# A change to a kernel

A Trainium2 kernel in raw Bass. Each change is traced through the code before it is run; then its result is given, and at the end why.

## The inputs

From the reference program:

~~~python
D_MODEL = 1024
BATCH = 1
SEQ = 512
DEPTH = 1
CHUNK = 64
EPS = 1e-6
MLA_HEADS = 8
MLA_Q_RANK = 384
MLA_KV_RANK = 256
MLA_NOPE = 64
MLA_ROPE = 32
MLA_V = 64
MLA_QK = MLA_NOPE + MLA_ROPE
ROPE_THETA = 10000.0
Q_BLOCK = 128
RWKV_HEADS = 8
RWKV_HEAD = 64
RWKV_DIM = RWKV_HEADS * RWKV_HEAD
W_LORA = 64
A_LORA = 64
G_LORA = 128
LN_X_EPS = 64e-5
MIX_WIDTH = MLA_HEADS * MLA_V + RWKV_DIM
MLA_COLS = MLA_Q_RANK + MLA_KV_RANK + MLA_ROPE
RWKV_COLS = 3 * RWKV_DIM + W_LORA + A_LORA + G_LORA
IN_COLS = MLA_COLS + RWKV_COLS
MLA_SPLITS = (MLA_Q_RANK, MLA_Q_RANK + MLA_KV_RANK)
RWKV_SPLITS = (RWKV_DIM, 2 * RWKV_DIM, 3 * RWKV_DIM, 3 * RWKV_DIM + W_LORA, 3 * RWKV_DIM + W_LORA + A_LORA)
PEER_HEADS = 8
N_KEYS = 128
N_EXPERTS = N_KEYS * N_KEYS
PEER_DQ = 256
PEER_DHALF = PEER_DQ // 2
PEER_TOPK = 16
TOK_BLOCK = 128
CONV_CH = D_MODEL // 2
CONV_K = 31
CONV_GROUPS = 8
POOL_CH = D_MODEL // 2
POOL_WINDOWS = (2, 4, 8, 16)
N_POOL_GROUPS = len(POOL_WINDOWS)
FFN_K = 3
def setup_inputs(seed=0):
    out = dict(first_inputs(seed))
    for name, value in second_inputs(seed + 1).items():
        if name != "x":
            out[name + "_2"] = value
    return out
def setup_inputs(seed=0):
    import zlib
    import numpy as np
    out = dict(_drawn_inputs(seed))
    spreads = {}
    factors = {'g_cq': 2.83,
     'g_qnorm': 2.874,
     'g_knorm': 3.053,
     'g_attn_out': 9.706,
     'w2': 2.963,
     'a0': 2.846,
     'ln_x_w': 14.013,
     'ln_x_b': 13.756,
     'g_ffn': 8.037,
     'b_ada_2': 8.0,
     'b_dw_a_2': 8.0,
     'ln_a_g_2': 200.0,
     'ln_a_b_2': 200.0,
     'pool_scale_2': 164.107,
     'ln1_b_2': 2.854,
     'b_dw_f_2': 27.502,
     'ln2_b_2': 2.831}
    for name, (base, spread) in spreads.items():
        noise = np.random.default_rng([zlib.crc32(name.encode()), seed]).standard_normal(out[name].shape)
        drawn = base * np.exp(spread * noise) if base else spread * noise
        out[name] = __import__('jax').numpy.asarray(drawn.astype(out[name].dtype))
    for name, factor in factors.items():
        out[name] = (out[name] * factor).astype(out[name].dtype)
    return out
~~~

## The kernel

This version passes the check below. Parts that the changes do not touch are left out, as marked.

~~~python
from contextlib import ExitStack
import numpy as np
import concourse.bass as bass
from concourse import mybir
ALU = mybir.AluOpType
ACT = mybir.ActivationFunctionType
F32 = mybir.dt.float32
I32 = mybir.dt.int32
U32 = mybir.dt.uint32
AX = mybir.AxisListType.X
P = 128
S = 512
NT = S // P
D = 1024
KD = D // P
# ... lines 16 to 20 left out
DR = 32
HALF = DR // 2
QR = 384
KVR = 256
MLA_COLS = QR + KVR + DR
# ... lines 26 to 29 left out
LEVELS = 7
NK = 128
# ... lines 32 to 54 stand in the diff
]
FIRST_A, FIRST_D = {}, {}
_a = _d = 0
for _name, _na, _nd in JOBS:
    FIRST_A[_name], FIRST_D[_name] = _a, _d
# ... lines 60 to 64 left out
def unit_job(u):
    return FIRST_A["att"] + u + sum(pr_after(v) is not None for v in range(u))
def pr_job(m):
    if m < PR_EARLY:
# ... lines 69 to 80 stand in the diff
    for name, w in items:
# ... lines 82 to 88 stand in the diff
        ("r_k", 4), ("c", 8), ("b_mod", 32), ("w_conv", 4 * CONV_K), ("b_conv", 4), ("ln_a_g", 4),
        ("ln_a_b", 4), ("pool_scale", 8), ("w_ff", 44 * 3), ("b_ff", 44)]
VEC, NVEC = _cols(VECS)
ROW1, NROW1 = _cols([("g_q", DQK), ("g_k", DQK), ("g_attn", RD), ("ln_x_w", RD), ("ln_x_b", RD)])
ROW2, NROW2 = _cols([("b_g1", D), ("b_g2", D), ("ln1_g", D), ("ln1_b", D), ("ln2_g", D), ("ln2_b", D)])
def constants():
    c = np.zeros((P, NCONST), np.float32)
    def put(name, v):
        a, b = CONST[name]
        c[:, a:b] = v
# ... lines 99 to 104 stand in the diff
    lev = [np.concatenate([m[0:64, 0:64], m[64:128, 64:128]], 0) for m in lev]
    put("level", np.pad(np.concatenate(lev, 1), ((0, 0), (0, LEVELS * P - 64 * len(lev)))))
    put("strict", i < j)
# ... lines 108 to 117 left out
def build(nc, x, pos, cst, vec, row1, gffn, row2, w_in, w_uq, w_uk, w_uv, lora, w_o, w_pq, keys, uv,
          w_ada, w_in2, w_pw, w_pool, w_out, w_up, w_down, out):
    with ExitStack() as ctx:
        def sb(name, shape, dt=F32):
            return ctx.enter_context(nc.sbuf_tensor(name, shape, dt))
        X = sb("X", [P, NT, D])
        HN = sb("HN", [P, NT, D])
        HT = sb("HT", [P, KD, S])
        WR = sb("WR", [P, NWR, CH])
# ... lines 127 to 129 left out
        RW = sb("RW", [P, 2048])
# ... lines 131 to 133 left out
        def cc(name):
            return C[:, CONST[name][0]:CONST[name][1]]
# ... lines 136 to 140 left out
        def ar(a, n, *dims):
            v = AR[:, a:a + n]
            if len(dims) == 1:
                return v.rearrange("p (a b) -> p a b", a=dims[0])
            if len(dims) == 2:
                return v.rearrange("p (a b c) -> p a b c", a=dims[0], b=dims[1])
            return v
        ident = cc("ident")
# ... lines 149 to 159 left out
                 "sscan", "Lm", "ffgelu", "var", "rstd"]
# ... lines 161 to 167 stand in the diff
            n[name] += 1
            ins.then_inc(s[name], 1)
        QK = ar(0, 6144).rearrange("p (t g d) -> p t g d", t=NT, g=2 * H)
# ... lines 171 to 177 left out
        SG, CS, AT, KK, GT, E1, E2 = (ar(2048 * i, 2048, 4) for i in range(4, 11))
# ... lines 179 to 186 left out
        def XT(h):
            a = 512 * BY_HALF.index(h)
            return WR[:, 0, a:a + 512]
        MATS = [ar(4096, 3072).rearrange("p (m h n) -> p m h n", m=3, h=H),
                ar(18432, 3072).rearrange("p (m h n) -> p m h n", m=3, h=H)]
# ... lines 192 to 199 stand in the diff
        def y0(k):
            return HT[:, 4 + k // 2, P + P * (k % 2):2 * P + P * (k % 2)]
# ... lines 202 to 253 left out
        GEL = small(RING)
        csil2 = small(8)
# ... lines 256 to 262 stand in the diff
        col_chunk(w_in, 0, 512, "a", FIRST_A["pm"] + 3)
        col_chunk(w_in, 512, 160, "d", FIRST_D["pm"] + 3)
        col_chunk(w_uq, 0, 768, "d", FIRST_D["q"] + 3, 3)
# ... lines 266 to 284 stand in the diff
            col_chunk(w_in2, 512 * i, 512, ch, (FIRST_A if ch == "a" else FIRST_D)["in2"] + j)
        chunks.append((4096, w_pw.rearrange("(k p) n -> p k n", p=P), 4, "d", FIRST_D["pw"] + 7))
# ... lines 287 to 295 left out
        EARLIER = [[j for j in range(i) if SLOTS[j] == SLOTS[i]] for i in range(len(chunks))]
        s_down = ctx.enter_context(nc.semaphore("down_chunk"))
# ... lines 298 to 304 stand in the diff
        assert at == len(chunks)
        def chunk(pe, number, k=None):
            cols, _, kk, _, _ = chunks[number]
            pe.wait_ge(w_sem[SLOTS[number]], 16 * (len(EARLIER[number]) + 1))
            return HOME[SLOTS[number]][:, 0:cols].rearrange("p (k n) -> p k n", k=k or kk)
        block = ctx.enter_context(nc.Block())
        @block.sync
        def _(sp):
            for t in range(NT):
                sp.dma_start(X[:, t, :], x[P * t:P * t + P, :]).then_inc(s["in_x"], 16)
            sp.dma_start(C[:, :], cst).then_inc(s["in_const"], 16)
            sp.dma_start(V[:, :], vec).then_inc(s["in_const"], 16)
            sp.dma_start(RW[:, 0:NROW1], row1).then_inc(s["in_const"], 16)
            sp.dma_start(posi[:, :], pos).then_inc(s["in_const"], 16)
            def load(i):
                cols, src, k, _, _ = chunks[i]
                if EARLIER[i]:
                    _, _, _, chan, job = chunks[EARLIER[i][-1]]
                    if chan == "down":
# ... lines 324 to 330 stand in the diff
                dst = HOME[SLOTS[i]][:, 0:cols]
                if len(src.shape) == 3:
                    dst = dst.rearrange("p (k n) -> p k n", k=k)
# ... lines 334 to 340 stand in the diff
                    sp.wait_ge(s["row2free"], 1)
                    sp.dma_start(R2, row2).then_inc(s["in_row2"], 16)
            for t in range(NT):
                sp.wait_ge(s["fin"], t + 1)
                sp.dma_start(out[P * t:P * t + P, :], X[:, t, :]).then_inc(s["out_done"], 16)
            sp.wait_ge(s["out_done"], 16 * NT)
        @block.tensor
        def _(pe):
            cnt = {"a": 0, "d": 0}
            def bank(chan):
                j = cnt[chan]
                cnt[chan] += 1
                if j >= 4:
                    pe.wait_ge(s[chan + "_free"], j - 3)
                return (PA if chan == "a" else PD)[:, j % 4, :]
            def full(chan, ins):
                ins.then_inc(s[chan + "_full"], 1)
# ... lines 358 to 362 left out
            def product(chan, pairs, w=512, rows=P):
                b = bank(chan)[0:rows, 0:w]
                for i, (lhsT, rhs) in enumerate(pairs):
                    ins = nc.tensor.matmul(b, lhsT, rhs, start=(i == 0), stop=(i == len(pairs) - 1))
                full(chan, ins)
# ... lines 368 to 371 left out
            def turn(ready, count=1):
# ... lines 373 to 379 left out
            pe.wait_ge(s["d_free"], FIRST_D["pm"])
# ... lines 381 to 389 left out
            pe.wait_ge(s["d_free"], FIRST_D["q"])
# ... lines 391 to 407 left out
            pe.wait_ge(s["a_free"], FIRST_A["att"])
            pe.wait_ge(s["d_free"], FIRST_D["att"])
            units = [(t, h) for t in range(NT) for h in range(H)]
            for u in range(len(units) + 2):
# ... lines 412 to 423 left out
                if u >= 2:
                    t, h = units[u - 2]
                    pe.wait_ge(s["d_free"], FIRST_D["att"] + (1 if u == 2 else 2 * (u - 2)))
                    product("d", [(PT[:, (u - 2) % 2, P * j:P * j + P], VA[:, j, 64 * h:64 * h + 64])
                                  for j in range(t + 1)], 64)
                if pr_after(u) is not None:
# ... lines 430 to 446 stand in the diff
            for m in range(4):
                product("a", [(lw[0:64, P * m:P * m + P], LT[0:64, 2, :])])
            for m in range(4):
# ... lines 450 to 462 stand in the diff
                for m in range(4):
                    o = 8 * t + 2 * m
# ... lines 465 to 475 stand in the diff
                transposes("d", [AT[:, m, P * t:P * t + P] for m in range(4)])
            fa, fz, fd = FIRST_A["inv"], FIRST_A["invz"], FIRST_D["invz"]
# ... lines 478 to 486 left out
            def token_block(z, q, i, o):
                h = BY_HALF[2 * q + i // 4]
                hd, tok = 64 * (h % 2), P * (i % 4) + o
# ... lines 490 to 492 left out
            for q in range(4):
                half_blocks("a", lambda i, o: (token_block(AT, q, i, o), token_block(KK, q, i, o), o))
# ... lines 495 to 502 stand in the diff
                    if lev == 1:
# ... lines 504 to 541 left out
            for c in range(NT):
# ... lines 543 to 573 left out
                b = bank("a")
                for h, hv in heads:
# ... lines 576 to 584 stand in the diff
            for half in range(2):
                product("d", [(y0(k), w[half][:, k, :]) for k in range(KD)])
            turn_block("xn2", 0, "ad")
            pe.wait_ge(s["a_free"], FIRST_A["pq0"])
            pe.wait_ge(s["d_free"], FIRST_D["yT"])
# ... lines 590 to 606 stand in the diff
                turn_block("ycomb", t, "ad")
            pe.wait_ge(s["a_free"], FIRST_A["wo"])
            pe.wait_ge(s["d_free"], FIRST_D["wo"])
# ... lines 610 to 613 left out
                    turn_block("xn2", t - 1, "ad")
# ... lines 615 to 626 stand in the diff
                    if k == TURN_AT and t > 0:
                        turn_block("xn3", t - 1, "aa")
                    if k == ROWS_AT and t == NT - 1:
# ... lines 630 to 636 stand in the diff
                                               start=(k == 0), stop=(k == NSEL - 1))
                        if k == NSEL - 1:
# ... lines 639 to 644 stand in the diff
            pe.wait_ge(s["d_free"], FIRST_D["in2"])
# ... lines 646 to 670 left out
            pe.wait_ge(s["a_free"], FIRST_A["up"])
            pe.wait_ge(s["d_free"], FIRST_D["up"])
# ... lines 673 to 699 left out
        def _(act):
            A = nc.scalar.activation
            def take():
                j = n["a_free"]
                act.wait_ge(s["a_full"], j + 1)
                return PA[:, j % 4, :]
# ... lines 706 to 711 left out
            def turned_block(dst, t, k0, scale=None, bias=None):
                b = take()
                if scale is None:
                    tell(nc.scalar.copy(dst[:, k0:k0 + 4, P * t:P * t + P],
                                        b.rearrange("p (k n) -> p k n", k=4)), "a_free")
                    return
                for i in range(4):
                    k = k0 + i
                    tell(A(dst[:, k, P * t:P * t + P], b[:, P * i:P * i + P], ACT.Identity, scale=scale(k),
                           bias=bias(k)), "a_free" if i == 3 else "act")
# ... lines 722 to 758 left out
            for t in range(NT):
                for h in range(H):
# ... lines 761 to 763 left out
                    if u >= 2:
                        act.wait_ge(s["d_full"], FIRST_D["att"] + (1 if u == 2 else 2 * u - 4))
# ... lines 766 to 769 left out
                    if pr_after(u) is not None:
                        raw(pr_after(u))
# ... lines 772 to 780 stand in the diff
            for m in range(4):
                tell(A(SG[:, m, :], take(), ACT.Sigmoid, bias=vv("w0", m)), "a_free")
            for m in range(4):
# ... lines 784 to 794 stand in the diff
            act.wait_ge(s["d_full"], FIRST_D["tok"])
            tell(A(E1[:, :, :], CS[:, :, :], ACT.Exp, scale=-KAPPA), "rexp")
            tell(A(E2[:, :, :], CS[:, :, :], ACT.Exp, scale=KAPPA), "rexp")
            act.wait_ge(s["Lm"], 3)
# ... lines 799 to 814 stand in the diff
                    b = take()
                    if lev > 1:
                        act.wait_ge(s["d_full"], FIRST_D["invz"] + 4 + 8 * (lev - 2) + 2 * q + 2)
# ... lines 818 to 820 left out
            for c in range(NT):
                if c == NT - 1:
                    tell(nc.scalar.copy(y0_half(0), take().rearrange("p (a b n) -> p a b n", a=2, b=2)), "a_free")
                for i, dst in enumerate((FS[c % 2][:, 0, :], FS[c % 2][:, 1, :], HN[:, c, 512:1024])):
# ... lines 825 to 833 stand in the diff
            tell(nc.scalar.copy(HT[:, 4:8, 3 * P:4 * P], take().rearrange("p (k n) -> p k n", k=4)), "a_free")
# ... lines 835 to 841 left out
            for t in range(1, NT + 1):
                if t < NT:
# ... lines 844 to 855 stand in the diff
            def turned_both(t):
                for k0 in (0, 4):
                    turned_block(HT, t, k0, lambda k: modc[:, 8 + k:9 + k], lambda k: modc[:, k:k + 1])
# ... lines 859 to 865 stand in the diff
                    if t > 0 and k == TURN_AT + 2:
# ... lines 867 to 874 left out
                    act.wait_ge(s["dots"], turn_ + 1)
                    tell(A(GEL[:, j:j + 1], DOT[:, j:j + 1], ACT.Gelu), "gelu")
# ... lines 877 to 885 stand in the diff
                tell(A(SGA[:, m, :], take(), ACT.Sigmoid), "a_free")
# ... lines 887 to 918 left out
        def _(dve):
            tt, ts, stt = nc.vector.tensor_tensor, nc.vector.tensor_scalar, nc.vector.scalar_tensor_tensor
            ttr = nc.vector.tensor_tensor_reduce
            def take():
                j = n["d_free"]
                dve.wait_ge(s["d_full"], j + 1)
                return PD[:, j % 4, :]
# ... lines 926 to 939 left out
            def turned_block(dst, t, scale=None, bias=None):
                b = take()
                if scale is None:
                    tell(nc.vector.tensor_copy(dst[:, 4:8, P * t:P * t + P],
                                               b.rearrange("p (k n) -> p k n", k=4)), "d_free")
                    return
                for k in range(4, 8):
                    tell(ts(dst[:, k, P * t:P * t + P], b[:, P * (k - 4):P * (k - 4) + P], scale(k), bias(k),
                            ALU.mult, ALU.add), "d_free" if k == 7 else "dve")
# ... lines 949 to 996 left out
            dve.wait_ge(s["a_full"], FIRST_A["pm"])
            dve.wait_ge(s["d_full"], FIRST_D["pm"])
# ... lines 999 to 1048 left out
            def mix(m):
                dst = (RT, KT, VT, LT)[m // 4][:, m % 4, :]
                dve.wait_ge(s["a_free"], pr_job(m) + 1)
# ... lines 1052 to 1056 left out
            for u in range(len(units) + 2):
                if u < len(units):
                    t, h = units[u]
                    nk = P * (t + 1)
                    dve.wait_ge(s["a_full"], unit_job(u) + 1)
# ... lines 1062 to 1064 left out
                if 1 <= u <= len(units):
                    t, h = units[u - 1]
                    b = take()
                    if u >= 3:
                        dve.wait_ge(s["d_full"], FIRST_D["att"] + 2 * (u - 3) + 3)
# ... lines 1070 to 1094 left out
            dve.wait_ge(s["a_free"], FIRST_A["lora"] + 12)
# ... lines 1096 to 1107 left out
                    tell(nc.vector.tensor_tensor_scan(CS[:, m, sl], cc("ones"), SG[:, m, sl], 0.0,
                                                      ALU.mult, ALU.add), "dve")
# ... lines 1110 to 1173 left out
            def mask64(m_):
# ... lines 1175 to 1181 stand in the diff
                link(tt(blocks(XI[:, q, :]), blocks(b), mask64(LOW0), ALU.mult), "d_free")
# ... lines 1183 to 1188 left out
            for lev in range(1, LEVELS - 1):
                top = lev == LEVELS - 2
                for q in range(4):
# ... lines 1192 to 1201 left out
                    else:
# ... lines 1203 to 1206 left out
                        dve.wait_ge(s["a_full"], fz + 4 * (lev - 1) + q + 1)
# ... lines 1208 to 1218 left out
            def output_norm(t):
                dve.wait_ge(s["a_free"], chain_a(t) + 3)
# ... lines 1221 to 1227 stand in the diff
                link(nc.vector.tensor_reduce(st, h3(y), AX, ALU.add))
# ... lines 1229 to 1248 left out
            for c in range(NT):
                if c + 1 < NT:
                    matrices(c + 1)
                if c + 1 < NT:
# ... lines 1253 to 1255 left out
                    if c > 0:
                        dve.wait_ge(s["a_full"], chain_a(c - 1) + 3)
# ... lines 1258 to 1278 left out
            def projected(t):
                for half in range(2):
                    b = take()
                    xs = X[:, t, 512 * half:512 * half + 512]
                    link(tt(xs, xs, b, ALU.add), "d_free")
                rms_row("xn2", t, GF)
# ... lines 1285 to 1303 left out
            def select(t, step):
                c4 = CAND.rearrange("p (h a b) -> p h a b", h=H, a=TOPK)
                halves = s1v.rearrange("p (h q k) -> p h q k", h=H, q=2)
                pa_, pb_ = i1u[:, 0:128], i1u[:, 128:256]
                acc_ = [SS[t][:, 0:NSEL], SS[t][:, NSEL:2 * NSEL]]
                eq = CAND.rearrange("p (k a) -> p k a", k=NSEL)
                link()
                if step == 0:
                    dve.wait_ge(s["a_free"], FIRST_A["s0"] + 4 if t == 0 else FIRST_A["s"] + 4 * t)
                if step < 10:
                    top_sixteen(step % 5, s1v, i1u, SS[t], NK, 8 * (step // 5), 8 * (step // 5) + 8)
                elif step < 12:
                    for h in range(4 * (step - 10), 4 * (step - 10) + 4):
                        tell(tt(c4[:, h, :, :], halves[:, h, 0, :].unsqueeze(2).broadcast_to([P, TOPK, TOPK]),
                                halves[:, h, 1, :].unsqueeze(1).broadcast_to([P, TOPK, TOPK]), ALU.add), "dve")
                elif step < 22:
                    i = step - 12
                    top_sixteen(i % 5, tpv, tpu, CAND, TOPK * TOPK, 4 * (i // 5), 4 * (i // 5) + 4)
                elif step == 22:
                    g3 = GATE[:, t % 2, :].rearrange("p (h k) -> p h k", h=H)
                    p3 = tpv.rearrange("p (h k) -> p h k", h=H)
                    if t >= 2:
                        dve.wait_ge(s["diag"], NSEL * (t - 1))
                    tell(tt(g3, p3, p3[:, :, 0:1].broadcast_to([P, H, TOPK]), ALU.subtract), "topk")
                    link(nc.vector.tensor_copy(s1v[:, :], i1u[:, :]))
                    tell(ts(pa_, tpu[:, :], 4, None, ALU.logical_shift_right), "dve")
                    tell(ts(pb_, tpu[:, :], 15, None, ALU.bitwise_and), "dve")
                    dve.wait_ge(s["topk"], t + 1)
                elif step < 32:
                    q, i = divmod(step - 23, 4) if step < 31 else (1, 4)
                    if i == 0:
                        link(nc.vector.tensor_copy(tpv[:, :], (pa_, pb_)[q]))
                        tell(tt(eq, tpv.unsqueeze(2).broadcast_to([P, NSEL, TOPK]),
                                cc("iota").unsqueeze(1).broadcast_to([P, NSEL, TOPK]), ALU.is_equal), "dve")
                    elif i < 3:
                        for h in range(4 * (i - 1), 4 * (i - 1) + 4):
                            e3 = c4[:, h, :, :]
                            tell(tt(e3, e3, halves[:, h, q, :].unsqueeze(1).broadcast_to([P, TOPK, TOPK]), ALU.mult),
                                 "dve")
                    elif i == 3:
                        tell(nc.vector.tensor_reduce(acc_[q], eq, AX, ALU.add), "dve")
                    else:
                        link(stt(acc_[0], acc_[0], float(NK), acc_[1], ALU.mult, ALU.add))
                        link(nc.vector.tensor_copy(IDX[:, t % 2, :], acc_[0]), "idx")
# ... lines 1348 to 1366 left out
            def layer_step(step, t):
# ... lines 1368 to 1384 left out
                else:
# ... lines 1386 to 1396 stand in the diff
                link(ts(modc[:, o + 8:o + 16], modc[:, o + 8:o + 16], 1.0, None, ALU.add))
            gates(0)
            def added(t):
                for half in range(2):
                    b = take()
                    xs = X[:, t, 512 * half:512 * half + 512]
# ... lines 1403 to 1409 stand in the diff
                    if t > 0 and k in NORM_AT:
                        layer_step(NORM_AT.index(k), t - 1)
                    if t == NT - 1 and DIAG_AT <= k < DIAG_AT + 32 and k % 4 == 0:
                        for i in (2 * ((k - DIAG_AT) // 4), 2 * ((k - DIAG_AT) // 4) + 1):
# ... lines 1414 to 1426 stand in the diff
            layer_rows("xn3", NT - 1, X[:, NT - 1, :], HN[:, NT - 1, :])
# ... lines 1428 to 1449 left out
            dve.wait_ge(s["a_full"], FIRST_A["in2"])
# ... lines 1451 to 1459 left out
            for m, w in enumerate(POOL):
# ... lines 1461 to 1464 left out
                step = 1
# ... lines 1466 to 1512 left out
            for j in range(NF):
                for i in range(2):
# ... lines 1515 to 1517 left out
                    dve.wait_ge(s["a_free"], FIRST_A["up"] + 2 * j + i + 1)
# ... lines 1519 to 1535 left out
        def _(pool):
            for t in range(NT):
# ... lines 1538 to 1553 stand in the diff
    from concourse import mybir as _mybir
# ... lines 1555 to 1570 left out
    lora = _np.concatenate([_np.concatenate([f("w2")[0], f("a2")[0]], 0), f("g2")[0]], 1)
    keys = f("sub_keys")[0].transpose(3, 0, 1, 2).reshape(P, 16 * NK)
    uv = _np.concatenate([f("expert_u")[0], f("expert_v")[0]], 1)
# ... lines 1574 to 1592 left out
~~~

## The check

Each version is built for the chip and then run in the instruction-level simulator with its race detector on. The run must end, and the outputs must be finite and agree with the reference within bounds. A version can fail by a data race, a semaphore race, a deadlock, NaN or inf, wrong values, a read of memory that it has not written, or a refusal by the build. The simulator fills memory that was never written with NaN and refuses most reads of bytes that still belong to an earlier tile. The race detector takes semaphore waits and drains, with what follows from them, as order. Queue order serves between TensorE's matmuls and transposes, except in the row-tile case below; on another engine it does not order a compute instruction's write after an earlier compute instruction's read, whatever the distance. It also counts as data races, when nothing orders them, two engines on one PSUM bank and 32-partition quadrant, reads included; two matmuls from different row tiles of one tiling mode into one bank and quadrant; and two Pool instructions in which different Q7 cores both read or both write the same 16 partitions, the cores being counted from each operand's start partition. A wait on an engine's compute instruction covers its earlier compute instructions. Most reads of SBUF or PSUM bytes last written under another tensor's name are refused, padding included.

## Change 1, to the kernel above

~~~diff
--- before.py
+++ after.py
@@ -32,23 +32,35 @@
 TOPK = 16
 NSEL = H * TOPK
 RING = 8
+SEVEN = 49
+def ring_slot(turn):
+    return turn % 7 if turn < SEVEN else (turn - SEVEN) % RING
+def ring_before(turn):
+    if turn == SEVEN + 7:
+        return None
+    before = turn - (7 if turn < SEVEN + 7 else RING)
+    return before if before >= 0 else None
+def ring_uses(turn):
+    before = ring_before(turn)
+    return 1 if before is None else 1 + ring_uses(before)
 CONV_K = 31
 POOL = (2, 4, 8, 16)
 D_FF = 2816
 NF = D_FF // P
 ALPHA = 2.0 ** 0.25
 DIAG_AT, ROWS_AT = 32, 80
-ADD_AT, NORM_AT, TURN_AT, EXP_AT = 2, (6, 10, 14), 24, 112
+ADD_AT, NORM_AT, TURN_AT, EXP_AT = 2, (6, 10, 14), 24, 119
 STEPS = 32
 SELECT_AT = [15 + 3 * i for i in range(STEPS)]
-GATES_AT = 120
+SELECT_FIRST = [38 + (5 * i) // 2 for i in range(STEPS)]
+GATES_AT = 124
 CH = 4096
 NWR = 3
 JOBS = [
     ("hT", 4, 4), ("pm", 4, 4), ("cT", 3, 2), ("q", 4, 4), ("kv", 4, 4), ("qkT", 12, 8),
-    ("att", 40, 64), ("pr", 2, 0), ("ada0", 1, 0), ("lora", 12, 0), ("ada1", 7, 0), ("kn", 0, 4), ("bonus", 0, 1),
+    ("att", 40, 64), ("pr", 2, 0), ("ada0", 1, 0), ("lora", 12, 0), ("ada1", 23, 0), ("kn", 0, 4), ("bonus", 0, 1),
     ("tok", 4, 8),
-    ("inv", 8, 0), ("ada8", 2, 0), ("invz", 24, 48), ("chain", 15, 28),
+    ("inv", 8, 0), ("invz", 24, 48), ("chain", 13, 28),
     ("wo0", 0, 2), ("x0", 1, 1), ("pq0", 16, 0), ("s0", 4, 0), ("yT", 3, 3), ("wo", 3, 9),
     ("pq", 16, 0), ("s", 12, 0), ("acc", 12, 8), ("in2", 24, 4), ("ln", 0, 2), ("pw", 0, 8),
     ("yb", 0, 8), ("wout", 4, 12), ("up", 44, 0), ("down", 4, 4), ("end", 0, 0),
@@ -69,12 +81,10 @@
         return FIRST_A["qkT"] + m
     return FIRST_A["att"] + 4 * (m - PR_EARLY) + 3 if m < PR_IN_ATT else FIRST_A["pr"] + m - PR_IN_ATT
 def chain_a(c):
-    return FIRST_A["chain"] + 3 * c + (2 if c >= 1 else 0) + (1 if c >= 3 else 0)
+    return FIRST_A["chain"] + 3 * c + (1 if c >= 3 else 0)
 def ada_job(i):
-    for name, first in (("ada0", 0), ("ada1", 1), ("ada8", 8)):
-        if first <= i < first + dict((nm, na) for nm, na, nd in JOBS)[name]:
-            return FIRST_A[name] + i - first
-    return FIRST_A["chain"] + 3 + i - 10
+    return FIRST_A["ada1"] + 2 * (i - 1) if i > 0 else FIRST_A["ada0"]
+PQ_IN_PEER, SCORE_AT = 6, 24
 PQ_SECOND = [12, 13, 14, 15, 0, 1, 2, 3, 4, 5, 6, 7, 8, 9, 10, 11]
 def _cols(items):
     at, n = {}, 0
@@ -82,7 +92,7 @@
         at[name] = (n, n + w)
         n += w
     return at, n
-CONST, NCONST = _cols([("ident", P), ("ones", P), ("zero", P), ("lowrow", P), ("negrow", P),
+CONST, NCONST = _cols([("ident", P), ("ones", P), ("sel", P), ("lowrow", P), ("negrow", P),
                        ("level", LEVELS * P), ("strict", P), ("incl", P), ("heads", P), ("head2", 2),
                        ("invfreq", HALF), ("iota", TOPK), ("cnt", 4 * 16)])
 VECS = [("g_mix", 8), ("mu", 14), ("g_cq", 3), ("g_ckv", 2), ("w0", 4), ("a0", 4), ("k_k", 4), ("k_a", 4),
@@ -99,6 +109,7 @@
     i, j = np.arange(P)[:, None], np.arange(P)[None, :]
     put("ident", i == j)
     put("ones", 1.0)
+    put("sel", (i % 32 == 0) & (j == 0))
     lev = [((j & (1 << l)) > 0) & ((i & (1 << l)) == 0) & ((i >> (l + 1)) == (j >> (l + 1)))
            for l in range(LEVELS - 1)]
     lev += [lev[0].T, i == j]
@@ -161,7 +172,7 @@
         s = {}
         for nm in names:
             s[nm] = ctx.enter_context(nc.semaphore(nm))
-        w_sem = [ctx.enter_context(nc.semaphore(f"w_slot{i}")) for i in range(NWR + 4)]
+        w_sem = [ctx.enter_context(nc.semaphore(f"w_slot{i}")) for i in range(NWR + 5)]
         uv_full = [ctx.enter_context(nc.semaphore(f"uv_full{i}")) for i in range(RING)]
         n = {nm: 0 for nm in names}
         def tell(ins, name):
@@ -192,8 +203,9 @@
         FS = [ar(4096 + 3072, 1024, 2), ar(18432 + 3072, 1024, 2)]
         UV = AR[:, 0:RING * 2048].rearrange("p (r n) -> p r n", r=RING)
         QPT0 = ar(18432, 2048, 16)
-        QPT = WR[:, 1:3, :].rearrange("p a b -> p (a b)")[:, 0:6144].rearrange("p (m n) -> p m n", m=16)
-        SS = [ar(20480, 2048), HT[:, 0:4, :].rearrange("p a b -> p (a b)"), ar(20480, 2048), ar(18432, 2048)]
+        QPT = [WR[:, 2, 0:2048].rearrange("p (m n) -> p m n", m=16), WR[:, 2, 2048:4096].rearrange("p (m n) -> p m n", m=16), ar(18432, 2048, 16)]
+        ADAROW = [HN[:, i, 512:1024] for i in range(2)]
+        SS = [ar(20480, 2048), HT[:, 0:4, :].rearrange("p a b -> p (a b)"), ar(20480, 2048), RW]
         CAND = ar(16384, 2048)
         GF = C[:, CONST["lowrow"][0]:CONST["lowrow"][0] + D]
         ROWDIAG = HN[:, 0:2, :].rearrange("p a b -> p (a b)")
@@ -256,7 +268,7 @@
         STATE = [tmid, HN[:, NT - 1, 512:1024]]
         ffst = small(14 * NT)
         chunks = []
-        HOME = [WR[:, i, :] for i in range(NWR)] + [ar(4096 * i, 4096) for i in range(3)] + [ar(12288, 2048)]
+        HOME = [WR[:, i, :] for i in range(NWR)] + [ar(4096 * i, 4096) for i in range(3)] + [ar(14336, 2048), WR[:, 2, 2048:4096]]
         SLOTS = []
         def col_chunk(w, c0, w_cols, chan, job, k=KD):
             chunks.append((k * w_cols, w[:, c0:c0 + w_cols].rearrange("(k p) n -> p k n", p=P), k, chan, job))
@@ -266,19 +278,20 @@
         chunks.append((1024, w_uk.rearrange("(k p) n -> p k n", p=P), 2, "d", FIRST_D["kv"] + 3))
         chunks.append((1024, w_uv.rearrange("(k p) n -> p k n", p=P), 2, "d", FIRST_D["kv"] + 3))
         for i, w in enumerate((512, 512, 512, 256)):
-            col_chunk(w_in, MLA_COLS + 512 * i, w, "a", pr_job(min(4 * i + 3, 13)))
+            col_chunk(w_in, MLA_COLS + 512 * i, w, "a", pr_job(4 * i + 3) if i < 3 else FIRST_A["lora"] + 11)
         chunks.append((1024, lora, 1, "a", FIRST_A["lora"] + 11))
-        SLOTS += [0, 1, 2, 0, 1, 2, 0, 1, 2, 0]
+        SLOTS += [0, 1, 2, 0, 1, 2, 0, 1, 2, 7]
         for i in range(12):
-            col_chunk(w_ada, 512 * i, 512, "a", chain_a(3) + 2 if i == 5 else ada_job(i))
-        SLOTS += [1, 2, 0, 1, 2, 0, 1, 2, 1, 2, 1, 2]
-        for i in range(2):
-            col_chunk(w_o, 512 * i, 512, "a", FIRST_A["s"] + 11)
+            col_chunk(w_ada, 512 * i, 512, "a", chain_a(3) + 2 if i == 9 else ada_job(i))
+        SLOTS += [i % 3 for i in range(12)]
+        col_chunk(w_o, 0, 512, "d", FIRST_D["wo"] + 6)
+        col_chunk(w_o, 512, 512, "a", FIRST_A["s"] + 11)
         SLOTS += [1, 2]
         for i in range(4):
             col_chunk(w_pq, 512 * i, 512, "a", FIRST_A["pq"] + 15)
         chunks.append((2048, keys, 1, "a", FIRST_A["s"] + 11))
-        SLOTS += [4, 5, 0, 3, 6]
+        col_chunk(w_pq, 512, 512, "a", FIRST_A["pq"] + 11)
+        SLOTS += [4, 5, 0, 3, 6, 1]
         in2_order = [1, 0, 2, 3, 4, 5, 6]
         in2_last = [("a", 3), ("d", 3), ("a", 7), ("a", 11), ("a", 15), ("a", 19), ("a", 23)]
         for i, (ch, j) in zip(in2_order, in2_last):
@@ -298,7 +311,7 @@
         CNUM = {}
         at = 0
         for nm, cnt in (("pm", 2), ("uq", 1), ("uk", 1), ("uv", 1), ("pr", 4), ("lora", 1), ("ada", 12),
-                        ("wo", 2), ("pq", 4), ("keys", 1), ("in2", 7), ("pw", 1), ("pool", 1), ("wout", 2), ("up", 11),
+                        ("wo", 2), ("pq", 4), ("keys", 1), ("pq1", 1), ("in2", 7), ("pw", 1), ("pool", 1), ("wout", 2), ("up", 11),
                         ("down", 6)):
             CNUM[nm] = at
             at += cnt
@@ -324,7 +337,9 @@
                         sp.wait_ge(s_down, job + 1)
                     else:
                         sp.wait_ge(s[chan + "_full"], job + 1)
-                elif SLOTS[i] == 3:
+                elif SLOTS[i] == 7:
+                    sp.wait_ge(s["a_full"], pr_job(3) + 1)
+                elif SLOTS[i] in (3, 6):
                     sp.wait_ge(s["a_full"], chain_a(3) + 3)
                 elif SLOTS[i] > 3:
                     sp.wait_ge(s["a_full"], chain_a(2) + 3)
@@ -334,7 +349,7 @@
                 sp.dma_start(dst, src).then_inc(w_sem[SLOTS[i]], 16)
             for i in range(len(chunks)):
                 load(i)
-                if i == CNUM["ada"] + 9:
+                if i == CNUM["ada"] + 11:
                     sp.wait_ge(s["ct"], 4 * (LEVELS - 2))
                     sp.dma_start(GF, gffn).then_inc(s["in_gffn"], 16)
                 if i == CNUM["wout"]:
@@ -430,17 +445,28 @@
                     projection(pr_after(u))
             for m in range(PR_IN_ATT, 14):
                 projection(m)
-            def modulation(i):
+            def modulation_rows(i):
                 w = chunk(pe, CNUM["ada"] + i)
                 b = bank("a")
+                for k in range(KD):
+                    o = 32 * (k % 4)
+                    ins = nc.tensor.matmul(b[o:o + 32, :], csil2[:, k:k + 1].broadcast_to([P, 32]), w[:, k, :],
+                                           start=(k < 4), stop=(k >= 4))
+                full("a", ins)
+            def modulation_columns(i):
+                pe.wait_ge(s["a_free"], ada_job(i) + 1)
+                b = bank("a")
                 for m in range(4):
-                    for k in range(KD):
-                        for o in (0, 64):
-                            ins = nc.tensor.matmul(b[o:o + 64, m:m + 1], w[:, k, P * m + o:P * m + o + 64],
-                                                   csil2[:, k:k + 1], start=(k == 0), stop=(k == KD - 1))
+                    ins = nc.tensor.matmul(b[:, m:m + 1], ADAROW[i % 2][:, P * m:P * m + P], cc("sel")[:, 0:1],
+                                           start=True, stop=True)
                 full("a", ins)
+            def modulation(first, last):
+                for i in range(first, last):
+                    modulation_rows(i)
+                    if i > 0:
+                        modulation_columns(i - 1)
             pe.wait_ge(s["csil"], 1)
-            modulation(0)
+            modulation(0, 1)
             lw = chunk(pe, CNUM["lora"], 1)[:, 0, :]
             pe.wait_ge(s["lora_in"], 2)
             pe.wait_ge(s["prt"], 14)
@@ -450,13 +476,11 @@
                 product("a", [(lw[64:128, P * m:P * m + P], LT[64:128, 0, :])])
             for t in range(NT):
                 product("a", [(LT[:, 3, P * t:P * t + P], lw[:, 512:1024])])
-            modulation(1)
-            modulation(2)
+            modulation(1, 3)
             for m in range(4):
                 pe.wait_ge(s["kx_sq"], m + 1)
                 product("d", [(cc("heads"), E1[:, m, :])])
-            modulation(3)
-            modulation(4)
+            modulation(3, 5)
             pe.wait_ge(s["rkk"], 1)
             b = bank("d")
             for t in range(NT):
@@ -465,11 +489,11 @@
                     ins = nc.tensor.matmul(b[:, o:o + 2], E1[:, m, P * t:P * t + P], cc("head2"),
                                            start=True, stop=True)
             full("d", ins)
-            modulation(5)
+            modulation(5, 6)
             for t in range(NT):
                 transposes("d", [VT[:, m, P * t:P * t + P] for m in range(4)])
-            modulation(6)
-            modulation(7)
+            modulation(6, 12)
+            modulation_columns(11)
             pe.wait_ge(s["rhat"], 4)
             for t in range(NT):
                 transposes("a", [KT[:, m, P * t:P * t + P] for m in range(4)])
@@ -495,8 +519,6 @@
                 half_blocks("d", lambda i, o: (token_block(KK, q, i, o), token_block(AT, q, i, o), o))
             for q in range(4):
                 half_blocks("a", lambda i, o: (token_block(AT, q, i, 0), token_block(KK, q, i, 64), 0), True)
-            modulation(8)
-            modulation(9)
             for lev in range(1, LEVELS - 1):
                 top = lev == LEVELS - 2
                 for q in range(4):
@@ -576,9 +598,6 @@
                     ins = in_halves(b, hv, [(RT[:, h // 2, sl], st_[:, hv]), (mat[:, 1, h, :], VTOK[:, c, hv]),
                                             (mat[:, 2, h, :], sk_[:, hv])])
                 full("a", ins)
-                if c == 0:
-                    modulation(10)
-                    modulation(11)
             pe.wait_ge(s["a_free"], FIRST_A["x0"])
             pe.wait_ge(s["d_free"], FIRST_D["wo0"])
             w = [chunk(pe, CNUM["wo"] + half) for half in range(2)]
@@ -590,17 +609,16 @@
             for m in range(16):
                 wq = chunk(pe, CNUM["pq"] + m // 4)
                 product("a", [(wq[:, k, P * (m % 4):P * (m % 4) + P], x0(k)) for k in range(KD)], P)
-            def scores(q, tok):
-                for g4 in range(4):
-                    b = bank("a")
-                    for i in range(4):
-                        g = 4 * g4 + i
-                        ins = nc.tensor.matmul(b[:, P * i:P * i + P], q[:, g, tok:tok + P], kw[:, g, :],
-                                               start=True, stop=True)
-                    full("a", ins)
+            def scores(q, g4):
+                b = bank("a")
+                for i in range(4):
+                    g = 4 * g4 + i
+                    ins = nc.tensor.matmul(b[:, P * i:P * i + P], q[:, g, :], kw[:, g, :], start=True, stop=True)
+                full("a", ins)
             kw = chunk(pe, CNUM["keys"], 16)
             pe.wait_ge(s["a_free"], FIRST_A["s0"])
-            scores(QPT0, 0)
+            for g4 in range(4):
+                scores(QPT0, g4)
             for t in range(1, NT):
                 if t == 1:
                     pe.wait_ge(s["ycomb"], NT)
@@ -615,12 +633,19 @@
             turn_block("xn2", NT - 1, "ad")
             pe.wait_ge(s["a_free"], FIRST_A["pq"])
             pe.wait_ge(s["d_free"], FIRST_D["acc"])
-            for m in PQ_SECOND:
-                wq = chunk(pe, CNUM["pq"] + m // 4)
-                product("a", [(wq[:, k, P * (m % 4):P * (m % 4) + P], HT[:, k, P:S]) for k in range(KD)], S - P)
-            pe.wait_ge(s["a_free"], FIRST_A["s"])
-            for t in range(1, NT):
-                scores(QPT, P * (t - 1))
+            b_pq = [None]
+            def query(j, k0, k1):
+                m = PQ_SECOND[j]
+                wq = chunk(pe, CNUM["pq1"] if m // 4 == 1 else CNUM["pq"] + m // 4)
+                if k0 == 0:
+                    b_pq[0] = bank("a")
+                for k in range(k0, k1):
+                    ins = nc.tensor.matmul(b_pq[0][:, 0:S - P], wq[:, k, P * (m % 4):P * (m % 4) + P], HT[:, k, P:S],
+                                           start=(k == 0), stop=(k == KD - 1))
+                if k1 == KD:
+                    full("a", ins)
+            for j in range(16 - PQ_IN_PEER):
+                query(j, 0, KD)
             for t in range(NT):
                 acc = [bank("d"), bank("d")]
                 for k in range(NSEL):
@@ -630,7 +655,7 @@
                         pe.wait_ge(s["rowdiag"], 8)
                         for i in range(4):
                             product("a", [(cc("ones"), ROWDIAG[:, 512 * i:512 * i + 512])])
-                    j = k % RING
+                    j = ring_slot(NSEL * t + k)
                     pe.wait_ge(s["diag"], NSEL * t + k + 1)
                     for half in range(2):
                         ins = nc.tensor.matmul(acc[half], DG[:, j, :], UV[:, j, D + 512 * half:D + 512 * half + 512],
@@ -639,6 +664,12 @@
                             full("d", ins)
                     if k < NSEL - 1:
                         ins.then_inc(s["uv_used"], 1)
+                    if t == 0 and k < SCORE_AT:
+                        query(16 - PQ_IN_PEER + k // 4, 2 * (k % 4), 2 * (k % 4) + 2)
+                    elif t == 0 and k < SCORE_AT + 12:
+                        if k == SCORE_AT:
+                            pe.wait_ge(s["a_free"], FIRST_A["s"])
+                        scores(QPT[(k - SCORE_AT) // 4], (k - SCORE_AT) % 4)
                 pe.drain().then_inc(s["uv_used"], 1)
             turn_block("xn3", NT - 1, "aa")
             pe.wait_ge(s["a_free"], FIRST_A["in2"])
@@ -772,9 +803,14 @@
                     u += 1
             for m in range(PR_IN_ATT, 14):
                 raw(m)
-            def modulation(i):
+            def modulation(first, last):
+                for i in range(first, last):
+                    tell(nc.scalar.copy(ADAROW[i % 2], take()), "a_free")
+                    if i > 0:
+                        modulation_columns(i - 1)
+            def modulation_columns(i):
                 tell(nc.scalar.copy(modr[:, 4 * i:4 * i + 4], take()[:, 0:4]), "a_free")
-            modulation(0)
+            modulation(0, 1)
             act.wait_ge(s["prt"], 14)
             tell(A(LT[0:64, 2, :], LT[0:64, 0, :], ACT.Tanh), "lora_in")
             tell(A(LT[:, 3, :], LT[:, 1, :], ACT.Sigmoid), "lora_in")
@@ -784,11 +820,10 @@
                 tell(A(AT[:, m, :], take(), ACT.Sigmoid, bias=vv("a0", m)), "a_free")
             for t in range(NT):
                 tell(nc.scalar.copy(GT[:, t, :], take()), "a_free")
-            modulation(1)
-            modulation(2)
+            modulation(1, 3)
             roots(*[E2[:, m, :] for m in range(4)])
-            modulation(3)
-            modulation(4)
+            modulation(3, 5)
+            modulation(5, 6)
             act.wait_ge(s["Lm"], 1)
             tell(A(fdec[:, :], fdec[:, :], ACT.Exp, scale=-KAPPA), "rexp")
             act.wait_ge(s["Lm"], 2)
@@ -799,16 +834,14 @@
             act.wait_ge(s["d_full"], FIRST_D["tok"] + 4)
             tell(A(EQ[:, :, :], SG[:, :, :], ACT.Exp, scale=-KAPPA), "rexp")
             act.wait_ge(s["rexp"], n["rexp"])
-            for i in (5, 6, 7):
-                modulation(i)
+            modulation(6, 12)
+            modulation_columns(11)
             for t in range(NT):
                 tell(nc.scalar.copy(KTOK[:, t, :], take()), "a_free")
             for q in range(4):
                 tell(nc.scalar.copy(MT[:, q, :], take()), "a_free")
             for q in range(4):
                 tell(nc.scalar.copy(UR64[:, q, :], take()[0:64, :]), "a_free")
-            modulation(8)
-            modulation(9)
             for lev in range(1, LEVELS):
                 rows = slice(0, P) if lev < LEVELS - 1 else slice(64, P)
                 for q in range(4):
@@ -825,9 +858,6 @@
                     if c == NT - 1 and i == 1:
                         roots(st_a[:, 16:24])
                     tell(nc.scalar.copy(dst, take()), "a_free")
-                if c == 0:
-                    modulation(10)
-                    modulation(11)
                 if c in (1, 2):
                     roots(st_a[:, 16:24])
             roots(st_a[:, 0:1])
@@ -844,12 +874,15 @@
                     roots(st_a[:, t:t + 1])
                 if t >= 2:
                     turned_block(HT, t - 1, 0)
-            for m in PQ_SECOND:
-                tell(nc.scalar.copy(QPT[:, m, :], take()[:, 0:S - P]), "a_free")
-            act.wait_ge(s["idx"], 1)
-            for t in range(1, NT):
-                for g4 in range(4):
-                    tell(nc.scalar.copy(SS[t][:, 512 * g4:512 * g4 + 512], take()), "a_free")
+            def query(j):
+                b = take()
+                for t in range(1, NT):
+                    ins = nc.scalar.copy(QPT[t - 1][:, PQ_SECOND[j], :], b[:, P * (t - 1):P * t])
+                    tell(ins, "a_free" if t == NT - 1 else "act")
+            def scores(t, g4):
+                tell(nc.scalar.copy(SS[t][:, 512 * g4:512 * g4 + 512], take()), "a_free")
+            for j in range(16 - PQ_IN_PEER):
+                query(j)
             def gate_exp(t):
                 act.wait_ge(s["topk"], t + 1)
                 tell(A(GATE[:, t % 2, :], GATE[:, t % 2, :], ACT.Exp), "geluv")
@@ -859,7 +892,7 @@
             gate_exp(0)
             for t in range(NT):
                 for k in range(NSEL):
-                    j = k % RING
+                    j = ring_slot(NSEL * t + k)
                     turn_ = NSEL * t + k
                     if t > 0 and k == NORM_AT[1] - 1:
                         roots(ffv(t - 1))
@@ -877,9 +910,13 @@
                     act.wait_ge(s["gelu"], turn_ + 1)
                     tell(A(GEL[:, j:j + 1], GEL[:, j:j + 1], ACT.Copy, scale=GATE[:, t % 2, k:k + 1]), "gated")
                     act.wait_ge(s["gated"], turn_ + 1)
-                    if turn_ >= RING:
-                        act.wait_ge(s["uv_used"], turn_ - RING + 1)
+                    if ring_before(turn_) is not None:
+                        act.wait_ge(s["uv_used"], ring_before(turn_) + 1)
                     tell(A(DG[:, j, :], ident, ACT.Copy, scale=GEL[:, j:j + 1]), "diag")
+                    if t == 0 and k % 4 == 3 and k < SCORE_AT:
+                        query(16 - PQ_IN_PEER + k // 4)
+                    elif t == 0 and SCORE_AT <= k < SCORE_AT + 12:
+                        scores(1 + (k - SCORE_AT) // 4, (k - SCORE_AT) % 4)
             roots(ffv(NT - 1))
             turned_both(NT - 1)
             for m in range(4):
@@ -1175,7 +1212,7 @@
                 return m_.unsqueeze(1).broadcast_to([P, 8, 64])
             dve.wait_ge(s["d_free"], n["d_free"])
             dve.wait_ge(s["rhat"], 4)
-            dve.wait_ge(s["a_full"], ada_job(5) + 1)
+            dve.wait_ge(s["a_full"], ada_job(9) + 1)
             tell(nc.vector.memset(XTS[64:128, :, :, 0:64], 0.0), "tmid")
             for q in range(4):
                 b = take()
@@ -1221,7 +1258,7 @@
                 h4 = lambda z: z.rearrange("p (q e d) -> p q e d", q=4, e=2)
                 h3 = lambda z: z.rearrange("p (h d) -> p h d", h=H)
                 y = HN[:, t, 512:1024]
-                g_ = KK[:, :, P * t:P * t + P].rearrange("p q (e d) -> p q e d", e=2)
+                g_ = AT[:, :, P * t:P * t + P].rearrange("p q (e d) -> p q e d", e=2)
                 st = st_a[:, 16:24]
                 s4 = st.rearrange("p (q e) -> p q e", e=2)
                 bc = lambda z: z.unsqueeze(2).broadcast_to([P, H, 64])
@@ -1386,11 +1423,11 @@
                     tell(ts(HN[:, t, :], src, st[:, 12:13], v_, ALU.subtract, ALU.mult), "xn3")
             for step in range(STEPS):
                 select(0, step)
-                if step in (6, 13, 20):
-                    projected(1 + (6, 13, 20).index(step))
-                if step in (13, 20, 27):
-                    turned_block(HT, 1 + (13, 20, 27).index(step))
-            dve.wait_ge(s["a_free"], ada_job(11) + 1)
+                if step in (5, 9, 13):
+                    projected(1 + (5, 9, 13).index(step))
+                if step in (9, 13, 15):
+                    turned_block(HT, 1 + (9, 13, 15).index(step))
+            dve.wait_ge(s["a_free"], FIRST_A["ada1"] + 23)
             for o in (0, 16):
                 src_ = modr[:, 24 * o // 16:24 * o // 16 + 16]
                 link(tt(modc[:, o:o + 16], src_, vv("b_mod")[:, o:o + 16], ALU.add))
@@ -1403,7 +1440,7 @@
                     link(tt(xs, xs, b, ALU.add), "d_free")
             for t in range(NT):
                 for k in range(NSEL):
-                    j = k % RING
+                    j = ring_slot(NSEL * t + k)
                     turn_ = NSEL * t + k
                     if t > 0 and k == ADD_AT:
                         added(t - 1)
@@ -1414,13 +1451,14 @@
                             col = 16 + i if i < 8 else 32 + i
                             ins = ts(ROWDIAG[:, P * i:P * i + P], ident, modr[:, col:col + 1], None, ALU.mult)
                         ins.then_inc(s["rowdiag"], 1)
-                    if t + 1 < NT and k in SELECT_AT:
-                        select(t + 1, SELECT_AT.index(k))
+                    at_ = SELECT_FIRST if t == 0 else SELECT_AT
+                    if t + 1 < NT and k in at_:
+                        select(t + 1, at_.index(k))
                     if t + 1 < NT and k == GATES_AT:
                         gates(t + 1)
-                    dve.wait_ge(uv_full[j], 16 * (turn_ // RING + 1))
-                    if turn_ >= RING:
-                        dve.wait_ge(s["gelu"], turn_ - RING + 1)
+                    dve.wait_ge(uv_full[j], 16 * ring_uses(turn_))
+                    if ring_before(turn_) is not None:
+                        dve.wait_ge(s["gelu"], ring_before(turn_) + 1)
                     ttr(UV[:, j, 0:D], UV[:, j, 0:D], HN[:, t, :], 1.0, 0.0, ALU.mult, ALU.add,
                         DOT[:, j:j + 1]).then_inc(s["dots"], 1)
             added(NT - 1)
@@ -1538,16 +1576,16 @@
                 pool.wait_ge(s["idx"], t + 1)
                 for i in range(NSEL):
                     turn = NSEL * t + i
-                    if turn < 6:
+                    if turn < 4:
                         pool.wait_ge(s["a_full"], FIRST_A["pq"] + 4 * (turn // 2) + 4)
-                    if turn == 6:
+                    if turn == SEVEN + 7:
                         pool.wait_ge(s["a_full"], FIRST_A["s"] + 12)
-                    if turn >= RING:
-                        pool.wait_ge(s["uv_used"], turn - RING + 1)
+                    if ring_before(turn) is not None:
+                        pool.wait_ge(s["uv_used"], ring_before(turn) + 1)
                     nc.gpsimd.indirect_dma_start(
-                        UV[:, turn % RING, :], None, uv,
+                        UV[:, ring_slot(turn), :], None, uv,
                         bass.IndirectOffsetOnAxis(ap=IDX[:, t % 2, i:i + 1], axis=0),
-                    ).then_inc(uv_full[turn % RING], 16)
+                    ).then_inc(uv_full[ring_slot(turn)], 16)
 def kernel(**inputs):
     import numpy as _np
     import concourse.bacc as _bacc
~~~

### Trace

1. Inventory, in diff order.
- Constants: `ring_slot`/`ring_before`/`ring_uses`; EXP_AT 119, GATES_AT 124, SELECT_FIRST; JOBS ada1 23, ada8 gone, chain 13; `chain_a` and `ada_job` recomputed.
- CONST "zero" becomes "sel". w_sem gains one entry.
- Buffers: QPT becomes three tiles (two in WR[:,2], one at ar 18432). ADAROW is in HN[:,0:2,512:1024]. SS[3] becomes RW. HOME[6] moves to ar 14336, and HOME[7] is the upper half of WR[:,2].
- Loads: lora in slot 7, ada in `i % 3`, new jobs for w_o, a second w_pq chunk in slot 1, and the GF load moved.
- PE/ACT: modulation by rows then columns; six queries and twelve score jobs move into the peer loop.
- DVE: wait on ada_job(9), scratch `g_` in AT, projected/turned steps, ring waits. Pool: ring waits.

2. Job numbers for modulation. PE runs rows0 in "ada0", then rows1, cols0, rows2, cols1, ..., rows11, cols10, cols11. `ada_job(i)` = ada1 + 2(i-1) gives rows1 at +0, rows2 at +2, rows11 at +20; cols10 is +21 and cols11 +22. The total is 23, as JOBS says. ACT takes in the same order: (0,1), (1,3), (3,5), (5,6), (6,12), then columns 11. The chain loses two jobs, 15 to 13, and `chain_a` drops its +2.

3. Arithmetic of the rows. Each k writes `b[o:o + 32, :]`, o = 0, 32, 64, 96, then again for k = 4..7. `start=(k < 4)` is the first write in each quadrant, and the Trainium skill (PSUM page) clears bits per bank and quadrant written, so the four groups do not disturb each other. Each quadrant holds 32 equal rows. `sel` is 1 on partitions 0, 32, 64, 96 in column 0, so the column matmul sums the four partials once. All 128 rows are written, so no NaN enters. Output starts at 32-multiples are legal column tiles and K is 128, so there is no row-tile clash. The columns' four one-column groups each finish at once.

4. Can ACT overwrite ADAROW[i%2] while PE reads it? Rows2 goes to ADAROW[0], last read by cols0. ACT's take for rows2 waits for a later a_full than cols0's, and PE completes in order. In the other direction `pe.wait_ge(s["a_free"], ada_job(i) + 1)` stands before the read. Both close. HN columns 512:1024 are next written by ACT for UR64, after cols11 was taken. Earlier uses of that region stand in left-out lines.

5. Does blocking PE in modulation(6,12) deadlock? ACT reaches its part after the Lm waits and `d_full` tok+4. The four VT transposes that supply it are issued before modulation(6,12) on PE. The next PE work then waits for rhat anyway. No cycle appears in the printed lines.

6. Weight slots. Lora now sits in WR[:,2,2048:3072] beside the 2048-column fourth w_in chunk. Its load waits for pr_job(3)+1, the last read of the chunk spanning both halves. Ada 2 (slot 2) waits on that fourth chunk's job, now lora+11, so lora is not overwritten. Slot 0 ada chunks are 0, 3, 6, 9, which makes the DVE wait ada_job(9)+1 the right one before XTS. Slot 0's next load waits for chain_a(3)+3. w_o takes slots 1 and 2 after ada 10 and 11. CNUM gains "pq1", one more chunk, so the assert balances. Index 7 fits NWR+5 = 8 semaphores.

7. Second w_pq chunk in slot 1 waits for d_full wo+7. The d jobs are t=1: 0,1; t=2: 2,3 and turn 4; t=3: 5,6 and turn 7; final 8. Index 6 is the last product, so w_o's reads are done. Its own free job pq+11 is PQ_SECOND position 11, m = 7, the last use. DVE takes at steps 5, 9, 13, 15 give 0,1 / 2,3,4 / 5,6,7 / 8, matching PE.

8. Keys moved onto KK, and `g_` from KK to AT. Are the bytes of `g_` data or scratch? Its users are left out. The gate values have their own buffer GT; the shape suits a scratch slice freed per token block. The earlier keys load overwrote all of AT after chain_a(2)+3, so AT is dead to the chain by then. KK's new load waits for chain_a(3)+3, after every chain matmul. This holds only if `g_` is written before being read, which the printed lines do not show.

9. The ring. Turns 0..48 use slots 0..6; 49 gives 0, 55 gives 6, 56 gives 7, 57 gives 0. `ring_before(49)` = 42 (slot 0), `ring_before(55)` = 48 (slot 6), 56 gives None, 57 gives 49. Slot 0 has used 0,7,...,42, so turn 49 is its eighth use and waits for 128. Turn 511 gives slot 462 % 8 = 6, before = 503, also slot 6. DMA, DG and DOT all use the same predecessor, so one slot never has two gathers in flight. GEL's reuse follows through uv_used, the gather, and dots.

10. Ring against weights. Slots 0,1 hold w_pq chunk 3, read by the first four queries: pool waits pq+4. Slots 2,3 hold chunk 0: pq+8. Slots 4,5 hold chunk 1, which the second pass reads from slot 1's copy; first-pass reads precede idx. Slot 6 is AT, used by DVE before idx. Slot 7 is keys, and turn 56 waits for s+12, reached at k = 35. No ring turn is needed for that beyond 35, so there is no cycle.

11. Queries inside the loop. k = 0..23 makes six queries in two-step pieces; ACT drains at k%4 == 3 after diag k+1, and PE waits only for that diag. At k = 24 PE waits for a_free FIRST_A["s"], met by ACT's query at k = 23. QPT[2] overwrites QPT0 after s0 was read; QPT[0] and [1] overwrite w_o after its matmuls.

12. Score destinations. SS[2] shares SS[0]; the removed `act.wait_ge(s["idx"], 1)` is replaced in effect by `dots`, which DVE raises after select(0). SS[1] overlays HT, whose query reads precede the score matmul. SS[3] overwrites RW's 1728 row words after output_norm; ycomb and dots order it. Select(1) begins at k = 38 with a_free s+4, met at k = 27, and ends at 115, before Exp at 119 and gates at 124.

13. Does GF's DMA hit "sel"? GF starts at lowrow, after sel, and spans lowrow, negrow and part of level. Any left-out reader of "zero" would fail at build, but none is printed.

14. Weighing: no printed line fails. The riskiest new access is ACT's write of SS[2] over SS[0], closed by `act.wait_ge(s["dots"], turn_ + 1)`. Residual doubt lies in the unseen users of `g_`, "zero" and HN's upper half. The forecast is a pass.

Verdict before the run: it passes the check (chance of passing: 77 in 100).

### Result

The version passed the check. It also gave the right result on a Trainium2 chip.

## Why change 1 passed

A near version deadlocked:

~~~text
DeadlockException: Deadlock detected!
simulate(): machine quiescent with 39 timeline(s) still parked — deadlock:
  core 0 I-120: parked on SemWait { wait: SyncWait { sync_type: semaphore, id: 100, ant_name: Some("a_full"), wait_mode: sem_ge_imm, wait_value: Some(201), wait_reg: None }, receive_overhead_ns: 0 }
  core 0 I-12798: parked on SemWait { wait: SyncWait { sync_type: semaphore, id: 176, ant_name: Some("uv_full7"), wait_mode: sem_ge_imm, wait_value: Some(16), wait_reg: None }, receive_overhead_ns: 7 }
[cut]
~~~

From that version to this one (the hunks that bear on the fault; 4 others are left out):

~~~diff
--- before.py
+++ after.py
@@ -33,4 +33,15 @@
 NSEL = H * TOPK
 RING = 8
+SEVEN = 49
+def ring_slot(turn):
+    return turn % 7 if turn < SEVEN else (turn - SEVEN) % RING
+def ring_before(turn):
+    if turn == SEVEN + 7:
+        return None
+    before = turn - (7 if turn < SEVEN + 7 else RING)
+    return before if before >= 0 else None
+def ring_uses(turn):
+    before = ring_before(turn)
+    return 1 if before is None else 1 + ring_uses(before)
 CONV_K = 31
 POOL = (2, 4, 8, 16)
@@ -1446,7 +1457,7 @@
                     if t + 1 < NT and k == GATES_AT:
                         gates(t + 1)
-                    dve.wait_ge(uv_full[j], 16 * (turn_ // RING + 1))
-                    if turn_ >= RING:
-                        dve.wait_ge(s["gelu"], turn_ - RING + 1)
+                    dve.wait_ge(uv_full[j], 16 * ring_uses(turn_))
+                    if ring_before(turn_) is not None:
+                        dve.wait_ge(s["gelu"], ring_before(turn_) + 1)
                     ttr(UV[:, j, 0:D], UV[:, j, 0:D], HN[:, t, :], 1.0, 0.0, ALU.mult, ALU.add,
                         DOT[:, j:j + 1]).then_inc(s["dots"], 1)
@@ -1568,12 +1579,12 @@
                     if turn < 4:
                         pool.wait_ge(s["a_full"], FIRST_A["pq"] + 4 * (turn // 2) + 4)
-                    if turn == 7:
+                    if turn == SEVEN + 7:
                         pool.wait_ge(s["a_full"], FIRST_A["s"] + 12)
-                    if turn >= RING:
-                        pool.wait_ge(s["uv_used"], turn - RING + 1)
+                    if ring_before(turn) is not None:
+                        pool.wait_ge(s["uv_used"], ring_before(turn) + 1)
                     nc.gpsimd.indirect_dma_start(
-                        UV[:, turn % RING, :], None, uv,
+                        UV[:, ring_slot(turn), :], None, uv,
                         bass.IndirectOffsetOnAxis(ap=IDX[:, t % 2, i:i + 1], axis=0),
-                    ).then_inc(uv_full[turn % RING], 16)
+                    ).then_inc(uv_full[ring_slot(turn)], 16)
 def kernel(**inputs):
     import numpy as _np
~~~

The tightest place is UV slot 7. `ar(14336, 2048)` is its memory and now holds the keys, which the twelve score jobs read until `a_full` = FIRST_A["s"] + 12. JOBS sums to FIRST_A["pq"] = 185 and FIRST_A["s"] = 201, so that count is 213. PE issues those scores inside the peer loop, at k = 24 to 35, each after `pe.wait_ge(s["diag"], NSEL * t + k + 1)`.

The near version gathered into slot 7 at turn 7, behind `if turn == 7:` and the wait for 213. DVE's turn 7 needed that gather: the message shows a wait on `uv_full7` for 16. Without that turn `dots` never reaches 8 and `diag` never reaches 8, so PE stopped at k = 7 with `a_full` at 196: ten queries, plus one finished at k = 3. The parked wait for 201 is likely sync's load behind FIRST_A["pq"] + 15; Pool's wait for 213 is not in the printed part.

Here `ring_slot` uses seven slots through turn 55 and first gives slot 7 at turn 56. Turns 0 to 35 never need it, so score 12 is issued and the wait under `turn == SEVEN + 7` is met. Pool, `ring_uses` and `ring_before` agree on each slot's previous turn. The rule, that no gather needed at or before k = 35 may wait for the scores, comes from the code.

The trace in hindsight. Steps 9 and 10 decided it: slot 7 is first used at turn 56, while the scores end at k = 35. Step 14 instead names SS[2] over SS[0] as riskiest, though the near version broke at the keys slot.

Step 11 is false in "PE waits only for that diag": each query's first piece also calls `bank("a")`, which waits for `a_free`. The query at k = 8 is job 197 and needs 194; ACT has already freed it, so nothing changes.

Step 8 rested on left-out users of `g_`, step 13 on unseen readers of "zero", and step 4 on earlier users of HN. The pass settles these doubts for the simulator, and the separate correct chip run supports this version on trn2.

To carry over. When work that frees a buffer is moved inside a loop whose ring will reuse that buffer, compare the iteration that issues the last freeing read with the first iteration that needs the slot; the slot must be needed later.
